# A change to a kernel

A Trainium2 kernel in raw Bass. Each change is traced through the code before it is run; then its result is given, and at the end why.

## The inputs

From the reference program:

~~~python
D_MODEL = 1024
BATCH = 1
SEQ = 512
DEPTH = 1
SSD_EXPAND = 2
SSD_D_INNER = SSD_EXPAND * D_MODEL
SSD_HEAD_DIM = 64
SSD_N_HEADS = SSD_D_INNER // SSD_HEAD_DIM
SSD_N_GROUPS = 4
SSD_D_STATE = 128
SSD_CONV = 4
SSD_CHUNK = 128
SSD_CONV_DIM = SSD_D_INNER + 2 * SSD_N_GROUPS * SSD_D_STATE
ATT_HEAD_DIM = 64
ATT_N_HEADS = D_MODEL // ATT_HEAD_DIM
ATT_N_KV = 4
ATT_WINDOW = 128
ATT_BLOCK = 128
ATT_SCALE = ATT_HEAD_DIM ** -0.5
ROPE_THETA = 500000.0
ROPE_DIM = ATT_HEAD_DIM // 4
MOE_N_GROUPS = 8
MOE_EXPERTS_PER_GROUP = 8
MOE_N_EXPERTS = MOE_N_GROUPS * MOE_EXPERTS_PER_GROUP
MOE_TOP_K = 2
MOE_D_FF = 256
MOE_BLOCK = 128
RMS_EPS = 1e-6
COL_Z = SSD_D_INNER
COL_XBC = SSD_CONV_DIM
COL_DT = SSD_N_HEADS
COL_Q = ATT_N_HEADS * ATT_HEAD_DIM
COL_K = ATT_N_KV * ATT_HEAD_DIM
COL_V = ATT_N_KV * ATT_HEAD_DIM
COL_GATE = D_MODEL
IN_COLS = COL_Z + COL_XBC + COL_DT + COL_Q + COL_K + COL_V + 2 * COL_GATE
DEPTH_2 = 2
N_META = 16
BLOCK_Q = 128
SB_HEADS = 16
EPS = 1e-6
def setup_inputs(seed=0):
    out = dict(first_inputs(seed))
    for name, value in second_inputs(seed + 1).items():
        if name != "x":
            out[name + "_2"] = value
    return out
def setup_inputs(seed=0):
    import zlib
    import numpy as np
    out = dict(_drawn_inputs(seed))
    spreads = {}
    factors = {'ssd_norm_g': 2.845,
     'q_norm_g': 8.0,
     'k_norm_g': 7.701,
     'sinks': 64.0,
     'b_router_group': 4.063,
     'b_router_expert': 4.328,
     'kv_norm_g_2': 2.823,
     'kv_k_norm_g_2': 6.59,
     'b_norm_g_2': 5.737,
     'b_q_norm_g_2': 5.703,
     'b_subln_g_2': 3.027}
    for name, (base, spread) in spreads.items():
        noise = np.random.default_rng([zlib.crc32(name.encode()), seed]).standard_normal(out[name].shape)
        drawn = base * np.exp(spread * noise) if base else spread * noise
        out[name] = __import__('jax').numpy.asarray(drawn.astype(out[name].dtype))
    for name, factor in factors.items():
        out[name] = (out[name] * factor).astype(out[name].dtype)
    return out
~~~

## The kernel

This version passes the check below. Parts that the changes do not touch are left out, as marked.

~~~python
import math
from contextlib import ExitStack
import numpy as np
import concourse.bass as bass
from concourse import mybir
F32 = mybir.dt.float32
F32R = mybir.dt.float32r
I32 = mybir.dt.int32
ACT = mybir.ActivationFunctionType
ALU = mybir.AluOpType
AX = mybir.AxisListType
SET_EXP_TANH, SET_EXP_LN, SET_TRIG, SET_SILU, SET_SIGMOID = 0, 6, 9, 18, 2
NEG = -1.0e30
T2 = 528
TILES2 = [(0, 128), (128, 256), (256, 384), (384, 512), (512, 528)]
HALVES2 = [(0, 264), (264, 528)]
LAST = [(16, T2)]
WHOLE = [(0, 512)]
COLS8 = [128 * i for i in range(8)]
# ... lines 20 to 27 left out
    def up(self, *key):
        self.n += 1
        if key:
            self.at[key] = self.n
        return self.sem, 1
# ... lines 33 to 36 left out
    def to(self, *key):
        return self.sem, self.at[key] if self.counted else 1
    def now(self):
        return self.sem, self.n
class Use:
    def __init__(self, ap):
        self.ap, self.sig, self.value, self.prior, self.frees = ap, None, 1, None, {}
# ... lines 44 to 48 left out
    def landed(self):
        return self.sig.sem if self.sig else None, self.value
    def free(self, sig, *key):
        inc = sig.up(*key)
        self.frees[id(sig)] = (sig.sem, sig.n)
        return inc
# ... lines 55 to 63 left out
    def take(self, *key):
        u, j = self.of(*key), self.i % len(self.aps)
        self.i += 1
        u.ap, u.prior, self.latest[j] = self.aps[j], self.latest[j], u
        if self.sems:
            u.sig = self.sems[j]
            u.again()
        return u
    def of(self, *key):
        if key not in self.found:
            self.found[key] = Use(self.aps[0])
        return self.found[key]
# ... lines 76 to 82 left out
        rows, cols = key
# ... lines 84 to 87 left out
class Part:
    def __init__(self, t):
        self.t, self.n, self.at = t, t.shape[1], 0
    def take(self, n):
        self.at += n
        assert self.at <= self.n, (self.at, self.n)
        return self.t[:, self.at - n:self.at]
    def tiles(self, k, n):
        return self.take(k * n).rearrange("p (k n) -> p k n", n=n)
    def ring(self, k, n):
        return [self.take(n) for _ in range(k)]
def bc(ap, n):
    return ap.unsqueeze(len(ap.shape)).to_broadcast([*ap.shape, n])
def bmid(ap, n):
    return ap.unsqueeze(1).to_broadcast([ap.shape[0], n, ap.shape[1]])
def const_parts():
# ... lines 104 to 112 left out
    rot = np.zeros((128, 128))
# ... lines 114 to 144 left out
    def cols(v):
        return np.ascontiguousarray(v.reshape(-1, 128).T)
# ... lines 147 to 163 left out
def build(nc, d, out):
    ctx = ExitStack()
    with ctx:
# ... lines 167 to 189 left out
        n0 = 8 * T2 + nconst + nsmall
# ... lines 191 to 203 left out
        def tiles(k, n):
            return alloc(k * n).rearrange("p (k n) -> p k n", n=n)
        def bufs(k, n):
            return [alloc(n) for _ in range(k)]
        BR, XR = ring(PB[0:4]), ring(PB[4:8])
        w_sems = [sig(f"w{i}_landed") for i in range(7)]
        R = tiles(8, T2)
        C = {}
# ... lines 212 to 225 left out
        def part(name, o, n, dt=F32):
            assert n0 + o + n <= NA, name
            return Part(nc.alloc_sbuf_tensor_at(name, [128, n], dt, offset=floor + 4 * o))
        def whole(ap):
            return ap.bitcast(F32)
# ... lines 231 to 248 left out
        PIECES, AT = [], {}
# ... lines 250 to 269 left out
        for kind, i in OUT_A + OUT_S:
# ... lines 271 to 273 left out
            else:
                view, c0 = {"s": (win, 6688), "a": (win, 7712), "ya": (wao, 0)}[kind]
# ... lines 276 to 290 left out
        def piece_parts(n):
            view, k0, nk, c0, nc_ = PIECES[n]
# ... lines 293 to 297 left out
        def load_pieces(e, first, last):
            for n in range(first, last):
                view, k0, nk, c0, nc_ = PIECES[n]
# ... lines 301 to 332 left out
                e.tensor_tensor(lo, x, whole(hi), ALU.subtract).then_inc(*raw(n).of(n).free(Q1.pool if pool else Q1.dve, "lo", n))
        def piece_done(n):
            return (Q1.pool if lo_on_pool(n) else Q1.dve).to("lo", n)
        def dense(e, n, o, x, first=True, last=True):
# ... lines 337 to 396 left out
            e.tensor_scalar(t1, t1, 3.1415925, -3.1415925, ALU.min, ALU.max).then_inc(*L.dve.up("turned"))
# ... lines 398 to 452 left out
                    e.tensor_tensor(XL[:, k, :], x.ap, whole(XH[:, k, :]), ALU.subtract).then_inc(*x.free(N1.dve, "lo", k))
# ... lines 454 to 458 left out
                e.tensor_tensor(XL[:, k, :], x.ap, whole(XH[:, k, :]), ALU.subtract).then_inc(*x.free(N1.pool, "lo", k))
# ... lines 460 to 462 left out
        X = Stage("xbc")
# ... lines 464 to 540 left out
                    e.tensor_copy(xbc_turned(j), b.ap[:, :].rearrange("p (c n) -> p c n", n=128)).then_inc(*b.free(X.dve, "turned", j))
# ... lines 542 to 684 left out
                    e.tensor_tensor(q.ap, b.ap[:, :], SIN, ALU.mult).then_inc(*b.free(K.dve, "sin", t - 2))
                    e.wait_ge(*K.dve.now())
                    e.wait_ge(*K.pool.to("cos", t - 2))
                    e.tensor_tensor(qkv_out(t - 2), x.ap, q.ap, ALU.add).then_inc(*x.free(K.dve, "rotated", t - 2))
# ... lines 689 to 703 left out
                e.tensor_tensor(x.ap, x.ap, COS, ALU.mult).then_inc(*K.pool.up("cos", t))
# ... lines 705 to 735 left out
        def cols(i, n):
            return slice(i * n, i * n + n)
# ... lines 738 to 741 left out
        def mix_pe(e):
# ... lines 743 to 747 left out
            for what, i in MIX:
# ... lines 749 to 795 left out
                if what == "a0":
                    n_, kv = ATT_UNITS[i]
                    w = 256 if n_ else 128
                    k0 = (n_ - 1) * 128 if n_ else 0
# ... lines 800 to 803 left out
                    for hh in range(2):
                        for bb in range(2):
                            pr, h = cols(bb, 64), kv * 4 + 2 * hh + bb
# ... lines 807 to 821 left out
                if what == "a2":
                    n_, kv = ATT_UNITS[i]
                    w = 256 if n_ else 128
                    nk = w // 128
# ... lines 826 to 1158 left out
                    e.tensor_tensor(M8[:, i, :], b.ap[:, :], t.ap, ALU.mult).then_inc(*b.free(O.dve, "first", i))
# ... lines 1160 to 1237 left out
                e.tensor_tensor(SQS, SQ2.of(0).ap, SQ2.of(1).ap, ALU.add).then_inc(*SQ2.of(0).free(E.pool, "sq", 1))
# ... lines 1239 to 1242 left out
                e.tensor_tensor(SQS, SQS, SQ2.of(k).ap, ALU.add).then_inc(*SQ2.of(k).free(E.pool, "sq", k))
# ... lines 1244 to 1253 left out
        def route_act(e):
# ... lines 1255 to 1265 left out
            for c in range(4):
                for q in range(2):
# ... lines 1268 to 1274 left out
                    e.activation(f.ap.rearrange("p (k n) -> p k n", n=64), bv, ACT.Copy,
                                 scale=RS4[:, c:c + 1]).then_inc(*b.free(E.act, "hT", c, q))
# ... lines 1277 to 1279 left out
        def route_pe(e):
            logits_pe(e, 7)
            def turned(c, q):
                b = BR.take("hT", c, q)
                for s, n in b.before:
                    e.wait_ge(s, n)
                for j in range(4):
                    m = e.transpose(b.ap[:, cols(j, 128)], R[:, q * 4 + j, 16 + 128 * c:144 + 128 * c], C["ident"])
                m.then_inc(*E.pe.up("hT", c, q))
# ... lines 1289 to 1628 left out
                    e.tensor_tensor(u.ap.rearrange("p (c n) -> p c n", n=128), bmid(C["ident"], 4), bc(v, 128),
                                    ALU.mult).then_inc(*B.pool.up("diag", i))
# ... lines 1631 to 1803 left out
        HH, HL = (part(f"x_{n}2", o, 8 * T2, F32R).tiles(8, T2) for n, o in (("hi", 0), ("lo", 20608)))
        WS = ring([part(f"split{i}", o, 2048, F32R).take(2048) for i, o in enumerate((24832, 26880, 28928))])
        KW = ring([part(f"keep{i}", 40064 + 1024 * i, 1024).take(1024) for i in range(5)], w_sems[0:5])
        ONE, TWO = 4224, 30976
# ... lines 1808 to 1811 left out
        wq, wkv, wqb, wao2, wbo = (d["a_w_qkv_2"][0], d["kv_w_2"], d["b_w_q_2"][0], d["a_w_o_2"][0], d["b_w_o_2"][0])
        wmi, wmo = ([d[n][i] for i in range(2)] for n in ("mlp_w_in_2", "mlp_w_out_2"))
        plan = []
        for p in range(4):
            plan += [(wq, 0, 8, o + 256 * p + x, 128, None) for o in (0, 1024) for x in (0, 128)]
            plan += [(wq, k0, 4, 2048 + 256 * p, 256, None) for k0 in (0, 4)]
        AT_WAO = len(plan)
        plan += [(wao2, 0, 8, c, 128, None) for c in COLS8]
        MLP_ORDER = [("in", 0), ("in", 1), ("out", 0), ("in", 2), ("out", 1), ("in", 3), ("out", 2), ("out", 3)]
        AT_MLP = [len(plan), 0]
        def mlp_plan(n):
            return [(wmi[n], 0, 8, 1024 * q + c, 128, None) if f == "in" else (wmo[n], 8 * q, 8, c, 128, None)
                    for f, q in MLP_ORDER for c in COLS8]
        plan += mlp_plan(0)
        AT_KVQ = len(plan)
        for p in range(4):
            plan += [(wkv, 0, 8, 256 * p + x, 128, C["kvg"]) for x in (0, 128)]
# ... lines 1829 to 1835 stand in the diff
        class Feed:
            def __init__(self):
                rings.append(self)
# ... lines 1839 to 1845 stand in the diff
            def v(a):
                return a.rearrange("p (k c) -> p k c", c=nc_)
            return v(x), v(w[:, 0:1024]), v(w[:, 1024:2048])
        def split_sp(e):
            for n in range(len(plan)):
                view, k0, nk, c0, nc_, gain = plan[n]
                if n == 0:
                    e.wait_ge(*B.pe.to("meta"))
                if n == 3:
                    e.wait_ge(*NA1.S.pe.to("tokens"))
# ... lines 1856 to 1861 left out
                e.dma_start(u.ap.rearrange("p (k c) -> p k c", c=nc_),
                            wview(view, k0, k0 + nk, c0, c0 + nc_)).then_inc(*u.landing())
        def split_hi(e, upto):
            while hi_feed.n < min(upto, len(plan)):
                n = hi_feed.n
                hi_feed.n += 1
                u, w, gain, nk = KW.of(n), WS.take(n), plan[n][5], plan[n][2]
                x, hi, lo = split_parts(n)
                for s, v in w.before:
                    e.wait_ge(s, v)
                if n == 0:
# ... lines 1873 to 1885 stand in the diff
            feed, sig_ = (lo_feed_dve, S.dve) if dve else (lo_feed_pool, S.pool)
            while feed.n < min(upto, len(plan)):
                n = feed.n
# ... lines 1889 to 1903 stand in the diff
        def linear_pe(e, Z, n, key, splits, ready=None, halves_=None):
            XH2, XL2 = halves_ or (HH, HL)
            u = WS.of(n)
            x, hi, lo = split_parts(n)
            bs = [BR.take(*key, h) for h in range(len(splits))]
            for b in bs:
                for s, v in b.before:
                    e.wait_ge(s, v)
            e.wait_ge(*split_done(n))
            for k in range(8):
                if ready:
                    for s, v in ready(k):
                        e.wait_ge(s, v)
                for b, (n0, n1) in zip(bs, splits):
                    o = b.ap[:, 0:n1 - n0]
                    e.matmul(o, hi[:, k, :], XH2[:, k, n0:n1], start=k == 0, stop=False, skip_group_check=True)
                    e.matmul(o, hi[:, k, :], XL2[:, k, n0:n1], start=False, stop=False, skip_group_check=True)
                    m = e.matmul(o, lo[:, k, :], XH2[:, k, n0:n1], start=False, stop=k == 7, skip_group_check=True)
            m.then_inc(*u.free(Z.pe, *key))
        class Raw:
            def __init__(self, name, gains, n0, sq, sums, made):
                self.S, self.gains, self.n0, self.SQ, self.sums, self.made = Stage(name), gains, n0, ring(sq), sums, made
            def hi(self, e, k):
                e.wait_ge(*self.made(k))
                x, y = R[:, k, self.n0:T2], HH[:, k, self.n0:T2]
                if self.gains is None:
                    e.activation(y, x, ACT.Copy).then_inc(*self.S.act.up("hi", k))
                else:
                    e.activation(y, x, ACT.Copy, scale=self.gains[:, k:k + 1]).then_inc(*self.S.act.up("hi", k))
            def square(self, e, k):
# ... lines 1934 to 1937 left out
                e.activation(q.ap[:, self.n0:T2], R[:, k, self.n0:T2], ACT.Square).then_inc(*self.S.act.up("sq", k))
            def lo(self, e, k):
                e.wait_ge(*self.made(k))
                e.wait_ge(*self.S.act.to("hi", k))
                x, y, z = R[:, k, self.n0:T2], whole(HH[:, k, self.n0:T2]), HL[:, k, self.n0:T2]
                if self.gains is None:
                    e.tensor_tensor(z, x, y, ALU.subtract).then_inc(*self.S.dve.up("lo", k))
                else:
                    e.scalar_tensor_tensor(out=z, in0=x, scalar=self.gains[:, k:k + 1], in1=y, op0=ALU.mult,
                                           op1=ALU.subtract).then_inc(*self.S.dve.up("lo", k))
            def add(self, e, k):
# ... lines 1949 to 1953 left out
                first = a.ap if a else self.sums
                e.tensor_tensor(self.sums[:, at], first[:, at], q.ap[:, at], ALU.add).then_inc(*q.free(self.S.pool, "sum", k))
# ... lines 1956 to 1971 left out
            def roots_act(self, e, splits, tiles, power):
# ... lines 1973 to 1979 left out
                for i, (t0, t1) in enumerate(tiles):
                    e.activation(RST[0:t1 - t0, i:i + 1], b.ap[0:t1 - t0, i:i + 1], ACT.Ln, bias=C["eps"][0:t1 - t0, :],
                                 scale=1.0 / 1024).then_inc(*b.free(self.S.act))
# ... lines 1983 to 1990 left out
        QS, KS, OS = P1.tiles(8, T2), P1.tiles(8, T2), P1.tiles(8, T2)
        VS = P2.tiles(5, 1024)
        OSH, OSL = (part(f"a_{n}", o, 8 * T2, F32R).tiles(8, T2) for n, o in (("hi", ONE), ("lo", ONE + 8 * T2)))
# ... lines 1994 to 2006 left out
        for step in range(39):
# ... lines 2008 to 2043 left out
        def atta_pe(e):
            for what, i in ATTA:
# ... lines 2046 to 2069 left out
                if what == "z":
# ... lines 2071 to 2083 left out
                    for j, (a, ks, b, c) in enumerate(scored(i)):
                        hp, par = hs[a]
                        pr = cols(par, 64)
# ... lines 2087 to 2177 left out
        def atta_dve(e):
            for what, i in ATTA:
# ... lines 2180 to 2182 left out
                    e.tensor_tensor(OSL[:, k, :], OS[:, k, :], whole(OSH[:, k, :]), ALU.subtract).then_inc(*OA.dve.up("lo", k))
                if what == "lin":
                    p, j = i
                    split_lo(e, atta_weights(p, j) + (2 if j < 4 else 3), True)
                    if j < 4:
# ... lines 2188 to 2190 left out
                        for h, (n0, n1) in enumerate(HALVES2):
                            b = BR.of("qk", p, j, h)
                            O_, scale = (QS, 0.125) if j < 2 else (KS, 1.0)
# ... lines 2194 to 2226 left out
                    e.tensor_tensor(OSL[:, k, :], OS[:, k, :], whole(OSH[:, k, :]), ALU.subtract).then_inc(*OA.pool.up("lo", k))
# ... lines 2228 to 2276 left out
        def mlp_stage(layer, splits, raw, after):
            HB_ = [[part(f"hidden{layer}{n}{i}", o, 8 * T2, F32R).tiles(8, T2) for n, o in (("h", oh), ("l", ol))]
# ... lines 2279 to 2281 left out
            Z = Stage(f"mlp{layer}")
            order = [(f, q, i, AT_MLP[layer] + 8 * j + i) for j, (f, q) in enumerate(MLP_ORDER) for i in range(8)]
            def pe(e):
                for f, q, i, n in order:
# ... lines 2286 to 2296 left out
                    e.wait_ge(*split_done(n))
                    yh, yl = HB_[q % 2]
# ... lines 2299 to 2308 left out
            def act(e):
                for f, q, i, n in order:
                    split_hi(e, n + 2)
                    if f == "in":
                        yh, yl = HB_[q % 2]
# ... lines 2314 to 2316 left out
                        for h, (n0, n1) in enumerate(splits):
# ... lines 2318 to 2322 left out
                            e.activation(yh[:, i, n0:n1], x.ap[:, 0:n1 - n0], ACT.Copy).then_inc(*Z.act.up("hi", q, i, h))
# ... lines 2324 to 2326 left out
                        after.hi(e, i - 1)
                        after.square(e, i - 1)
                if after:
                    after.hi(e, 7)
# ... lines 2331 to 2336 stand in the diff
                            b, x = BR.of("in", layer, q, i, h), RX.of(q, i, h)
                            xa = x.ap[:, 0:n1 - n0]
                            e.wait_ge(*Z.act.to("relu", q, i, h))
                            e.tensor_tensor(xa, xa, b.ap[:, 0:n1 - n0], ALU.mult).then_inc(*b.free(Z.dve, "square", q, i, h))
                    else:
                        e.wait_ge(*Z.pe.to("out", q, i))
                        if q == i == 0:
                            e.wait_ge(*raw.S.act.to("roots"))
                        ts = [TX_.take(q, i, h) for h in range(len(splits))]
                        for h, (n0, n1) in enumerate(splits):
# ... lines 2347 to 2358 left out
            def pool(e):
                for f, q, i, n in order:
                    split_lo(e, n + 2, False)
                    if f == "in":
                        yh, yl = HB_[q % 2]
                        for h, (n0, n1) in enumerate(splits):
                            x = RX.of(q, i, h)
                            e.wait_ge(*Z.act.to("hi", q, i, h))
                            e.tensor_tensor(yl[:, i, n0:n1], x.ap[:, 0:n1 - n0], whole(yh[:, i, n0:n1]),
                                            ALU.subtract).then_inc(*x.free(Z.pool, "lo", q, i, h))
# ... lines 2369 to 2374 left out
        PNB = part("squares_b", ONE + 8 * T2, 3 * T2)
        NB = Raw("normb", None, 0, PNB.ring(2, T2), PNB.take(T2), lambda k: Z0.dve.to("x", 3, k))
        Z0 = mlp_stage(0, HALVES2, NM0, NB)
        P1, P2 = part("attention2", ONE, 16384), part("attention2_", TWO, 9088)
        QD, KD, OD = P1.tiles(8, T2), P1.tiles(8, T2), P1.tiles(8, T2)
        VD = P2.tiles(5, 1024)
        ODH, ODL = (part(f"b_{n}", o, 8 * T2, F32R).tiles(8, T2) for n, o in (("hi", ONE), ("lo", ONE + 8 * T2)))
        SCD = ring(P1.ring(3, 2 * T2))
        HX2, HQ2 = ring(P2.ring(4, 264)), ring(P2.ring(6, 264))
        WTD = ring(P2.ring(2, 640))
        sm = P2.take(16)
        LAM_INIT = 0.8 - 0.6 * math.exp(-0.3)
        NLAM, SUBG = sm[:, 2:3], sm[:, 3:4]
# ... lines 2388 to 2396 stand in the diff
            e.tensor_tensor(LB, lam4[:, :, 0, :], lam4[:, :, 1, :], ALU.mult).then_inc(*LM.dve.up())
            e.wait_ge(*LM.dve.now())
            e.tensor_reduce(out=sm[:, 0:2], in_=LB, op=ALU.add, axis=AX.X).then_inc(*LM.dve.up("lam"))
            e.wait_ge(*LM.act.to("lam"))
            e.tensor_tensor(NLAM, sm[:, 1:2], sm[:, 0:1], ALU.subtract).then_inc(*LM.dve.up())
            e.tensor_scalar(SUBG, C["subg"], 1.0 - LAM_INIT, None, ALU.mult).then_inc(*LM.dve.up())
            e.wait_ge(*LM.dve.now())
            e.tensor_scalar(NLAM, NLAM, -LAM_INIT, None, ALU.add).then_inc(*LM.dve.up("nlam"))
        program.append((None, normb_act, normb_dve, None, None))
# ... lines 2406 to 2416 stand in the diff
            return ((KD if j < 2 else QD)[:, 2 * p + j % 2, :], C["kkg"] if j < 2 else C["qqg"])
        def unit(i):
            hh, q = i // 4, i % 4
            kl = 144 + 128 * q
# ... lines 2421 to 2427 stand in the diff
                    n = attb_weights(p, j)
                    if j < 4:
                        linear_pe(e, PD, n, ("qkb", p, j), HALVES2, normed(NB) if p == j == 0 else None)
                        if p == j == 0:
                            NB.sums_pe(e, HALVES2, TILES2)
                    else:
# ... lines 2434 to 2438 left out
                        e.wait_ge(*split_done(n))
                        e.wait_ge(*split_done(n + 1))
# ... lines 2441 to 2447 left out
                        m.then_inc(*WS.of(n).free(PD.pe, "v", p, ti))
                        WS.of(n + 1).frees.update(WS.of(n).frees)
                    for h in range(2):
                        if 0 <= j - 2 < 4:
# ... lines 2452 to 2454 left out
                            e.wait_ge(*PD.dve.to("normed", p, j - 2, h))
                            e.matmul(b.ap[:, 0:264], C["rot"], HX2.of(p, j - 2, h).ap, start=True, stop=True).then_inc(*PD.pe.up("rot", p, j - 2, h))
                    for h in range(2):
                        if 0 <= j - 1 < 4:
# ... lines 2459 to 2461 left out
                            e.wait_ge(*PD.act.to("sq", p, j - 1, h))
                            e.matmul(b.ap[:, 0:264], C["blk"], HQ2.of(p, j - 1, h).ap, start=True, stop=True).then_inc(*PD.pe.up("blk", p, j - 1, h))
                if what == "c0":
                    hh, q, q0, kl, spans = unit(i)
                    if i % 8 == 0:
                        e.wait_ge(*PD.dve.to("rotated", i // 8, 3, 1))
                        e.wait_ge(*PD.act.to("v", i // 8, 3))
                        e.wait_ge(*PD.dve.to("v", i // 8, 4))
                    for a in range(2):
                        pr = cols(a, 64)
                        for h, (k0, k1) in enumerate(spans):
# ... lines 2473 to 2480 stand in the diff
                    for g, ks in enumerate(groups(q)):
                        b = XR.take("turn", i, g)
                        for s, v in b.before:
                            e.wait_ge(s, v)
                        e.wait_ge(*DA2.dve.to("mix", i))
                        for k in ks:
                            n = 16 if k == q + 1 else 128
                            c = (k - ks[0]) * 128
                            m = e.transpose(b.ap[0:n, c:c + 128], x[:, k * 128:k * 128 + n], C["ident"])
                        m.then_inc(*SCD.of(i).free(DA2.pe, "turn", i, g))
                if what == "c2":
                    hh, q, q0, kl, spans = unit(i)
                    b, w = BR.take("ov", i), WTD.of(i)
                    for s, v in b.before:
                        e.wait_ge(s, v)
                    e.wait_ge(*DA2.act.to("turned", i))
                    for k in range(q + 2):
# ... lines 2498 to 2514 stand in the diff
                    if j >= 4 and j % 2:
                        b, r = BR.of("vb", p, j - 4), ksize(j - 4)
                        e.wait_ge(*PD.pe.to("v", p, j - 4))
                        e.activation(VD[0:r, j - 4, cols(p, 256)], b.ap[0:r, 0:256], ACT.Copy, scale=RST[0:r, j - 4:j - 3]).then_inc(*b.free(PD.act, "v", p, j - 4))
                    if 0 <= j - 1 < 4:
                        for h in range(2):
                            b, q = XR.of("blkb", p, j - 1, h), HQ2.of(p, j - 1, h)
                            e.wait_ge(*PD.pe.to("blk", p, j - 1, h))
                            e.activation(q.ap, b.ap[:, 0:264], ACT.Ln, bias=C["eps"]).then_inc(*b.free(PD.act))
                            e.wait_ge(*PD.act.now())
                            e.activation(q.ap, q.ap, ACT.Exp, scale=-0.5).then_inc(*PD.act.up("rs", p, j - 1, h))
                    if j < 4:
                        for h in range(2):
                            x, q = HX2.of(p, j, h), HQ2.take(p, j, h)
                            for s, v in q.before:
                                e.wait_ge(s, v)
                            e.wait_ge(*PD.dve.to("cp", p, j, h))
                            e.activation(q.ap, x.ap, ACT.Square).then_inc(*PD.act.up("sq", p, j, h))
                if what == "c0":
                    hh, q, q0, kl, spans = unit(i)
                    x = SCD.take(i)
                    for s, v in x.before:
                        e.wait_ge(s, v)
                    for h, (k0, k1) in enumerate(spans):
# ... lines 2539 to 2545 stand in the diff
                        e.activation(y, y, ACT.Exp, bias=v[:, 2 + a:3 + a], accum_out=v[:, 4 + a:5 + a]).then_inc(*DA2.act.up("exp", i))
                if what == "c1":
                    hh, q, q0, kl, spans = unit(i)
                    w = WTD.take(i)
                    for s, v in w.before:
                        e.wait_ge(s, v)
                    for g, ks in enumerate(groups(q)):
                        b = XR.of("turn", i, g)
                        full = len([k for k in ks if k < q + 1]) * 128
                        e.wait_ge(*DA2.pe.to("turn", i, g))
                        if full:
# ... lines 2557 to 2585 stand in the diff
                        b, r = BR.of("vb", p, j - 4), ksize(j - 4)
                        e.wait_ge(*PD.pe.to("v", p, j - 4))
# ... lines 2588 to 2609 stand in the diff
                            b, x = BR.of("qkb", p, j, h), HX2.take(p, j, h)
                            for s, v in x.before:
                                e.wait_ge(s, v)
                            e.tensor_tensor(x.ap, b.ap[:, 0:264], RSB[:, n0:n1], ALU.mult).then_inc(*b.free(PD.dve, "cp", p, j, h))
                if what == "c0":
                    hh, q, q0, kl, spans = unit(i)
                    u, vec = SCD.of(i), VCD.take(i)
                    x, v = u.ap, vec.ap
                    for s, n in u.before + vec.before:
                        e.wait_ge(s, n)
                    for h, (k0, k1) in enumerate(spans):
                        b = XR.of("score", i, 1, h)
# ... lines 2622 to 2635 stand in the diff
                    e.tensor_tensor(v[:, 5:6], v[:, 5:6], NLAM, ALU.mult).then_inc(*DA2.dve.up())
                    e.tensor_scalar(x[:, 0:kl], x[:, 0:kl], v[:, 4:5], None, ALU.mult).then_inc(*DA2.dve.up())
                    e.wait_ge(*DA2.dve.now())
                    e.scalar_tensor_tensor(out=x[:, 0:kl], in0=x[:, T2:T2 + kl], scalar=v[:, 5:6], in1=x[:, 0:kl],
                                           op0=ALU.mult, op1=ALU.add).then_inc(*vec.free(DA2.dve, "mix", i))
                if what == "c2":
                    hh, q, q0, kl, spans = unit(i)
# ... lines 2643 to 2691 stand in the diff
                    NM1.lo(e, i - 1)
            NM1.lo(e, 7)
        program.append((outb_pe, outb_act, outb_dve, outb_pool, None))
        Z1 = mlp_stage(1, LAST, NM1, None)
        OUT = part("result", ONE, 4096).tiles(4, 1024)
# ... lines 2697 to 2707 left out
        def result_act(e):
            for c in range(4):
                b = BR.of("result", c, 1)
                e.wait_ge(*FIN.pe.to(c, 1))
                e.activation(OUT[:, c, 512:1024], b.ap[:, :], ACT.Copy).then_inc(*b.free(FIN.act, c))
# ... lines 2713 to 2729 left out
        for part in range(5):
# ... lines 2731 to 2741 left out
def host_arrays(i):
    cp, c2 = const_parts(), const2_parts()
# ... lines 2744 to 2768 left out
~~~

## The check

Each version is built for the chip and then run in the instruction-level simulator with its race detector on. The run must end, and the outputs must be finite and agree with the reference within bounds. A version can fail by a data race, a semaphore race, a deadlock, NaN or inf, wrong values, a read of memory that it has not written, or a refusal by the build. The simulator fills memory that was never written with NaN and refuses most reads of bytes that still belong to an earlier tile.

## Change 1, to the kernel above

~~~diff
--- before.py
+++ after.py
@@ -1829,7 +1829,7 @@
             plan += [(wqb, 0, 8, 256 * p + x, 128, C["bng"]) for x in (0, 128)]
             plan += [(wkv, k0, 4, 1024 + 256 * p, 256, C["kvg"]) for k0 in (0, 4)]
         AT_WBO = len(plan)
-        plan += [(wbo, 0, 8, c, 128, None) for c in COLS8]
+        plan += [(wbo, k0, 4, 256 * c, 256, None) for k0 in (0, 4) for c in range(4)]
         AT_MLP[1] = len(plan)
         plan += mlp_plan(1)
         S = Stage("split")
@@ -1839,7 +1839,7 @@
                 self.restart()
             def restart(self):
                 self.n = 0
-        hi_feed, lo_feed_dve, lo_feed_pool = Feed(), Feed(), Feed()
+        hi_feed, lo_feed_dve, lo_feed_pool, gain_feed = Feed(), Feed(), Feed(), Feed()
         def split_parts(n):
             view, k0, nk, c0, nc_, gain = plan[n]
             x, w = KW.of(n).ap, WS.of(n).ap
@@ -1873,13 +1873,20 @@
                     e.wait_ge(*F.dve.to("x", 31))
                 if n == 1:
                     e.wait_ge(*B.pe.to("yk", 7, 1))
-                e.wait_ge(*u.landed())
                 if gain is None:
-                    e.activation(hi, x, ACT.Copy).then_inc(*S.act.up("hi", n))
+                    e.wait_ge(*u.landed())
                 else:
-                    k0 = plan[n][1]
-                    for k in range(nk):
-                        e.activation(hi[:, k, :], x[:, k, :], ACT.Copy, scale=gain[:, k0 + k:k0 + k + 1]).then_inc(*S.act.up("hi", n))
+                    e.wait_ge(*S.dve.to("gain", n))
+                e.activation(hi, x, ACT.Copy).then_inc(*S.act.up("hi", n))
+        def split_gain(e, upto):
+            while gain_feed.n < min(upto, len(plan)):
+                n = gain_feed.n
+                gain_feed.n += 1
+                view, k0, nk, c0, nc_, gain = plan[n]
+                if gain is not None:
+                    e.wait_ge(*KW.of(n).landed())
+                    x = split_parts(n)[0]
+                    e.tensor_tensor(x, x, bc(gain[:, k0:k0 + nk], nc_), ALU.mult).then_inc(*S.dve.up("gain", n))
         def on_dve(n):
             return plan[n][5] is not None or AT_WAO <= n < AT_MLP[0] or plan[n][2] == 4
         def split_lo(e, upto, dve):
@@ -1889,15 +1896,10 @@
                 feed.n += 1
                 if on_dve(n) != dve:
                     continue
-                u, gain, nk, k0 = KW.of(n), plan[n][5], plan[n][2], plan[n][1]
+                u = KW.of(n)
                 x, hi, lo = split_parts(n)
                 e.wait_ge(*S.act.to("hi", n))
-                if gain is None:
-                    e.tensor_tensor(lo, x, whole(hi), ALU.subtract).then_inc(*u.free(sig_, "lo", n))
-                else:
-                    for k in range(nk):
-                        e.scalar_tensor_tensor(out=lo[:, k, :], in0=x[:, k, :], scalar=gain[:, k0 + k:k0 + k + 1],
-                                               in1=whole(hi[:, k, :]), op0=ALU.mult, op1=ALU.subtract).then_inc(*u.free(sig_, "lo", n))
+                e.tensor_tensor(lo, x, whole(hi), ALU.subtract).then_inc(*u.free(sig_, "lo", n))
         def split_done(n):
             return (S.dve if on_dve(n) else S.pool).to("lo", n)
         program.append((None, None, None, None, split_sp))
@@ -2331,6 +2333,7 @@
                     after.square(e, 7)
             def dve(e):
                 for f, q, i, n in order:
+                    split_gain(e, n + 4)
                     split_lo(e, n + 2, True)
                     if f == "in":
                         for h, (n0, n1) in enumerate(splits):
@@ -2388,9 +2391,13 @@
         LB = SCD.aps[0][:, 0:128].rearrange("p (a n) -> p a n", a=2)
         VCD = ring(P2.ring(3, 8))
         LM = Stage("lambda")
+        MASK2 = part("mask2", 46240, 256, F32R).tiles(2, 128)
+        IDENT2, NEG2 = MASK2[:, 0, :], MASK2[:, 1, :]
         def normb_act(e):
             e.wait_ge(*LM.dve.to("lam"))
             e.activation(sm[:, 0:2], sm[:, 0:2], ACT.Exp).then_inc(*LM.act.up("lam"))
+            for y, x in ((IDENT2, C["ident"]), (NEG2, C["amask"][:, 128:256])):
+                e.activation(y, x, ACT.Copy).then_inc(*LM.act.up("mask"))
         def normb_dve(e):
             lam4 = C["lam"].rearrange("p (a b n) -> p a b n", a=2, b=2)
             e.wait_ge(*Z0.dve.to("x", 3, 7))
@@ -2406,11 +2413,19 @@
         PD = Stage("qkvb")
         DA2 = Stage("diff")
         ATTB = [("lin", (0, j)) for j in range(9)]
-        for step in range(37):
-            ATTB += [(f, step - lag) for f, lag in (("c4", 5), ("c3", 4), ("c2", 3), ("c1", 2), ("c0", 0)) if 0 <= step - lag < 32]
+        PARTS = (24, 25, 26, 28, 29, 30, 32, 33)
+        for step in range(39):
+            def units(*lags):
+                return [(f, step - lag) for f, lag in lags if 0 <= step - lag < 32 and (f[0] == "c" or (step - lag) % 4 == 3)]
+            ATTB += units(("h3", 7), ("h1", 6), ("c2", 3), ("c1", 2), ("c0", 0))
             p, n = step // 8, step % 8
             if p < 3:
                 ATTB += [("lin", (p + 1, j)) for j in ([n] if n < 7 else [7, 8])]
+            if step in PARTS:
+                ATTB.append(("first", PARTS.index(step)))
+            if step in (34, 37):
+                ATTB.append(("second", range(4, 6) if step == 34 else range(6, 7)))
+            ATTB += units(("h0", 4), ("h2", 6), ("ce", 0))
         def attb_weights(p, j):
             return AT_KVQ + 6 * p + min(j, 4)
         def turned(p, j):
@@ -2421,7 +2436,23 @@
             return hh, q, 16 + 128 * q, kl, [(0, kl)] if q < 3 else HALVES2
         def groups(q):
             return [range(q + 2)] if q < 3 else [range(4), [4]]
+        def head_squares(i):
+            return QD[:, i // 4, 0:512]
+        def head_roots(i):
+            return KD[:, i // 4, 0:512]
+        def outb_product(e, b, i, ks):
+            k0 = ks.start // 4 * 4
+            x, hi, lo = split_parts(AT_WBO + k0 + i // 2)
+            c = cols(i % 2, 128)
+            for k in ks:
+                e.wait_ge(*OB_.pool.to("lo", k))
+                yh, yl = ODH[:, k, 16:T2], ODL[:, k, 16:T2]
+                e.matmul(b.ap[:, :], hi[:, k - k0, c], yh, start=k == k0, stop=False, skip_group_check=True)
+                e.matmul(b.ap[:, :], hi[:, k - k0, c], yl, start=False, stop=False, skip_group_check=True)
+                m = e.matmul(b.ap[:, :], lo[:, k - k0, c], yh, start=False, stop=k == k0 + 3, skip_group_check=True)
+            return m
         def attb_pe(e):
+            e.wait_ge(*LM.act.to("mask"))
             for what, i in ATTB:
                 if what == "lin":
                     p, j = i
@@ -2473,8 +2504,11 @@
                             b = XR.take("score", i, a, h)
                             for s, v in b.before:
                                 e.wait_ge(s, v)
-                            e.matmul(b.ap[:, 0:k1 - k0], QD[pr, hh, q0:q0 + 128], KD[pr, hh, k0:k1],
-                                     start=True, stop=True).then_inc(*DA2.pe.up("score", i, a, h))
+                            m = e.matmul(b.ap[:, 0:k1 - k0], QD[pr, hh, q0:q0 + 128], KD[pr, hh, k0:k1],
+                                         start=True, stop=k1 < kl, skip_group_check=True)
+                            if k1 == kl:
+                                m = e.matmul(b.ap[:, kl - 128 - k0:kl - k0], IDENT2, NEG2, start=False, stop=True, skip_group_check=True)
+                            m.then_inc(*DA2.pe.up("score", i, a, h))
                 if what == "c1":
                     hh, q, q0, kl, spans = unit(i)
                     x = SCD.of(i).ap
@@ -2498,17 +2532,31 @@
                         r = 16 if k == q + 1 else 128
                         m = e.matmul(b.ap[:, 0:128], VD[0:r, k, cols(hh, 128)], w.ap[0:r, cols(k, 128)], start=k == 0, stop=k == q + 1)
                     m.then_inc(*w.free(DA2.pe, "out", i))
-                if what == "c3" and i % 4 == 3:
+                if what == "h1":
                     b = BR.take("headnorm", i)
                     for s, v in b.before:
                         e.wait_ge(s, v)
                     e.wait_ge(*DA2.act.to("sq", i))
-                    e.matmul(b.ap[:, :], C["ones"], SCD.of("norm", i).ap[:, 0:512], start=True, stop=True).then_inc(*DA2.pe.up("sum", i))
+                    e.matmul(b.ap[:, :], C["ones"], head_squares(i), start=True, stop=True).then_inc(*DA2.pe.up("sum", i))
+                if what == "first":
+                    b = BR.take("oa", "b", i)
+                    for s, v in b.before:
+                        e.wait_ge(s, v)
+                    e.wait_ge(*split_done(AT_WBO + i // 2))
+                    outb_product(e, b, i, range(0, 4)).then_inc(*WS.of(AT_WBO + i // 2).free(OB_.pe, "first", i))
+                if what == "second":
+                    for j in range(4):
+                        if i.start == 4:
+                            b = XR.take("ob", j)
+                            for s, v in b.before:
+                                e.wait_ge(s, v)
+                            e.wait_ge(*split_done(AT_WBO + 4 + j // 2))
+                        outb_product(e, XR.of("ob", j), j, i)
         def attb_act(e):
             for what, i in ATTB:
                 if what == "lin":
                     p, j = i
-                    split_hi(e, attb_weights(p, j) + (2 if j < 4 else 3))
+                    split_hi(e, attb_weights(p, j) + 3)
                     if p == j == 0:
                         NB.roots_act(e, HALVES2, TILES2, -0.5)
                         e.wait_ge(*NB.S.act.now())
@@ -2539,7 +2587,9 @@
                         b = XR.of("score", i, 0, h)
                         e.wait_ge(*DA2.pe.to("score", i, 0, h))
                         e.activation(x.ap[:, k0:k1], b.ap[:, 0:k1 - k0], ACT.Copy, scale=0.125).then_inc(*b.free(DA2.act, "scores", i))
-                    v = VCD.of(i).ap
+                if what == "ce":
+                    hh, q, q0, kl, spans = unit(i)
+                    x, v = SCD.of(i), VCD.of(i).ap
                     e.wait_ge(*DA2.dve.to("max", i))
                     for a in range(2):
                         y = x.ap[:, a * T2:a * T2 + kl]
@@ -2557,29 +2607,27 @@
                             e.activation(w.ap[:, 0:full], b.ap[:, 0:full], ACT.Copy).then_inc(*b.free(DA2.act, "turned", i))
                         if ks[-1] == q + 1:
                             e.activation(w.ap[0:16, cols(q + 1, 128)], b.ap[0:16, full:full + 128], ACT.Copy).then_inc(*b.free(DA2.act, "turned", i))
-                if what == "c3" and i % 4 == 3:
-                    hh, u = i // 4, SCD.take("norm", i)
-                    x, y = u.ap[:, 0:512], u.ap[:, T2:T2 + 512]
-                    for s, v in u.before:
-                        e.wait_ge(s, v)
+                if what == "h0":
+                    for a in range(2):
+                        e.wait_ge(*DA2.pe.to("score", i, a, 1))
                     e.wait_ge(*DA2.dve.to("out", i))
-                    e.activation(x, OD[:, hh, 16:T2], ACT.Square).then_inc(*DA2.act.up("sq", i))
-                    b = BR.of("headnorm", i)
+                    e.activation(head_squares(i), OD[:, i // 4, 16:T2], ACT.Square).then_inc(*DA2.act.up("sq", i))
+                if what == "h2":
+                    b, y = BR.of("headnorm", i), head_roots(i)
                     e.wait_ge(*DA2.pe.to("sum", i))
                     e.activation(y, b.ap[:, :], ACT.Ln, bias=C["eps"], scale=1.0 / 128).then_inc(*b.free(DA2.act))
                     e.wait_ge(*DA2.act.now())
                     e.activation(y, y, ACT.Exp, scale=-0.5).then_inc(*DA2.act.up("rs", i))
-                if what == "c4" and i % 4 == 3:
+                if what == "first":
+                    split_hi(e, AT_WBO + i // 2 + 3)
+                if what == "h3":
                     hh = i // 4
                     e.wait_ge(*DA2.dve.to("head", hh))
-                    for a in range(2):
-                        e.wait_ge(*DA2.pe.to("score", i, a, 1))
                     e.activation(ODH[:, hh, 16:T2], OD[:, hh, 16:T2], ACT.Copy).then_inc(*OB_.act.up("hi", hh))
         def attb_dve(e):
             for what, i in ATTB:
                 if what == "lin":
                     p, j = i
-                    split_lo(e, attb_weights(p, j) + (2 if j < 4 else 3), True)
                     if p == j == 0:
                         e.wait_ge(*NB.S.act.to("roots"))
                     if j >= 4 and j % 2 == 0:
@@ -2588,22 +2636,27 @@
                         e.tensor_scalar(VD[0:r, j - 4, cols(p, 256)], b.ap[0:r, 0:256], RST[0:r, j - 4:j - 3], None, ALU.mult).then_inc(*b.free(PD.dve, "v", p, j - 4))
                     if 0 <= j - 2 < 4:
                         for h, (n0, n1) in enumerate(HALVES2):
-                            b, x, q = XR.of("rotb", p, j - 2, h), HX2.of(p, j - 2, h), HQ2.of(p, j - 2, h)
-                            out_, g = turned(p, j - 2)
+                            b, q = XR.of("rotb", p, j - 2, h), HQ2.of(p, j - 2, h)
                             e.wait_ge(*PD.pe.to("rot", p, j - 2, h))
                             if p == 0 and j == 2:
                                 e.wait_ge(*d_cs2.to(0))
                             e.tensor_tensor(q.ap, b.ap[:, 0:264], SIN2[:, n0:n1], ALU.mult).then_inc(*b.free(PD.dve, "sin", p, j - 2, h))
-                            e.wait_ge(*PD.dve.now())
-                            e.wait_ge(*PD.pool.to("cos", p, j - 2, h))
-                            e.tensor_tensor(out_[:, n0:n1], x.ap, q.ap, ALU.add).then_inc(*x.free(PD.dve, "rotated", p, j - 2, h))
-                            q.frees.update(x.frees)
                     if 0 <= j - 1 < 4:
                         for h in range(2):
                             x, q = HX2.of(p, j - 1, h), HQ2.of(p, j - 1, h)
                             e.wait_ge(*PD.act.to("rs", p, j - 1, h))
                             e.scalar_tensor_tensor(out=x.ap, in0=x.ap, scalar=turned(p, j - 1)[1], in1=q.ap,
                                                    op0=ALU.mult, op1=ALU.mult).then_inc(*PD.dve.up("normed", p, j - 1, h))
+                    split_gain(e, attb_weights(p, j) + 4)
+                    if 0 <= j - 2 < 4:
+                        out_, g = turned(p, j - 2)
+                        for h, (n0, n1) in enumerate(HALVES2):
+                            x, q = HX2.of(p, j - 2, h), HQ2.of(p, j - 2, h)
+                            e.wait_ge(*PD.dve.to("sin", p, j - 2, h))
+                            e.wait_ge(*PD.pool.to("cos", p, j - 2, h))
+                            e.tensor_tensor(out_[:, n0:n1], x.ap, q.ap, ALU.add).then_inc(*x.free(PD.dve, "rotated", p, j - 2, h))
+                            q.frees.update(x.frees)
+                    split_lo(e, attb_weights(p, j) + 3, True)
                     if j < 4:
                         e.wait_ge(*PD.pe.to("qkb", p, j))
                         for h, (n0, n1) in enumerate(HALVES2):
@@ -2622,14 +2675,18 @@
                         e.wait_ge(*DA2.pe.to("score", i, 1, h))
                         e.tensor_scalar(x[:, T2 + k0:T2 + k1], b.ap[:, 0:k1 - k0], 0.125, None, ALU.mult).then_inc(*b.free(DA2.dve))
                     xv = x.rearrange("p (a n) -> p a n", a=2)
-                    dg = xv[:, :, kl - 128:kl]
                     e.wait_ge(*DA2.act.to("scores", i))
                     e.wait_ge(*DA2.dve.now())
-                    e.tensor_tensor(dg, dg, bmid(C["amask"][:, 128:256], 2), ALU.add).then_inc(*DA2.dve.up())
-                    e.wait_ge(*DA2.dve.now())
-                    e.tensor_reduce(out=v[:, 0:2], in_=xv[:, :, 0:kl], op=ALU.max, axis=AX.X).then_inc(*DA2.dve.up())
-                    e.wait_ge(*DA2.dve.now())
-                    e.tensor_scalar(v[:, 2:4], v[:, 0:2], -1.0, None, ALU.mult).then_inc(*DA2.dve.up("max", i))
+                    e.tensor_reduce(out=v[:, 2:4], in_=xv[:, :, 0:kl], op=ALU.max, axis=AX.X, negate=True).then_inc(*DA2.dve.up("max", i))
+                if what == "first":
+                    split_lo(e, AT_WBO + i // 2 + 3, True)
+                    b, r = BR.of("oa", "b", i), R[:, i, 16:T2]
+                    e.wait_ge(*OB_.pe.to("first", i))
+                    e.tensor_tensor(r, r, b.ap[:, :], ALU.add).then_inc(*b.free(OB_.dve, "first", i))
+                if what == "ce":
+                    hh, q, q0, kl, spans = unit(i)
+                    vec, x = VCD.of(i), SCD.of(i).ap
+                    v = vec.ap
                     e.wait_ge(*DA2.act.to("exp", i))
                     e.reciprocal(v[:, 4:6], v[:, 4:6]).then_inc(*DA2.dve.up())
                     e.wait_ge(*DA2.dve.now())
@@ -2643,49 +2700,60 @@
                     b = BR.of("ov", i)
                     e.wait_ge(*DA2.pe.to("out", i))
                     e.tensor_copy(OD[:, hh, q0:q0 + 128], b.ap[:, 0:128]).then_inc(*b.free(DA2.dve, "out", i))
-                if what == "c3" and i % 4 == 3:
-                    hh, u = i // 4, SCD.of("norm", i)
+                if what == "h3":
+                    hh = i // 4
                     e.wait_ge(*DA2.act.to("rs", i))
-                    e.scalar_tensor_tensor(out=OD[:, hh, 16:T2], in0=OD[:, hh, 16:T2], scalar=SUBG, in1=u.ap[:, T2:T2 + 512],
-                                           op0=ALU.mult, op1=ALU.mult).then_inc(*u.free(DA2.dve, "head", hh))
+                    e.scalar_tensor_tensor(out=OD[:, hh, 16:T2], in0=OD[:, hh, 16:T2], scalar=SUBG, in1=head_roots(i),
+                                           op0=ALU.mult, op1=ALU.mult).then_inc(*DA2.dve.up("head", hh))
         def attb_pool(e):
             for what, i in ATTB:
-                if what == "c4" and i % 4 == 3:
+                if what == "h3":
                     hh = i // 4
                     e.wait_ge(*OB_.act.to("hi", hh))
                     e.tensor_tensor(ODL[:, hh, 16:T2], OD[:, hh, 16:T2], whole(ODH[:, hh, 16:T2]), ALU.subtract).then_inc(*OB_.pool.up("lo", hh))
                 if what == "lin" and 0 <= i[1] - 2 < 4:
                     for h, (n0, n1) in enumerate(HALVES2):
                         x = HX2.of(i[0], i[1] - 2, h)
-                        e.wait_ge(*PD.dve.to("sin", i[0], i[1] - 2, h))
+                        e.wait_ge(*PD.pe.to("rot", i[0], i[1] - 2, h))
                         e.tensor_tensor(x.ap, x.ap, COS2[:, n0:n1], ALU.mult).then_inc(*PD.pool.up("cos", i[0], i[1] - 2, h))
         program.append((attb_pe, attb_act, attb_dve, attb_pool, None))
         OB_ = Stage("outb")
-        WBO = [(i, AT_WBO + i) for i in range(8)]
         PM1 = part("squares_n", TWO, 3 * T2)
         NM1 = Raw("normm1", C["mg"][:, 8:16], 16, PM1.ring(2, T2), PM1.take(T2), lambda k: OB_.dve.to("x", k))
+        def outb_bank(i):
+            return (XR if i < 4 else BR).of("ob", i)
         def outb_pe(e):
-            for i, n in WBO:
-                linear_pe(e, OB_, n, ("ob", i), LAST, (lambda k: [OB_.pool.to("lo", k)]) if i == 0 else None, (ODH, ODL))
+            for i in range(8):
+                n = AT_WBO + 4 + i // 2
+                if i < 4:
+                    m = outb_product(e, outb_bank(i), i, range(7, 8))
+                else:
+                    b = BR.take("ob", i)
+                    for s, v in b.before:
+                        e.wait_ge(s, v)
+                    e.wait_ge(*split_done(n))
+                    m = outb_product(e, b, i, range(4, 8))
+                m.then_inc(*WS.of(n).free(OB_.pe, "ob", i))
         def outb_act(e):
             e.wait_ge(*DA2.pe.to("out", 31))
-            for i, n in WBO:
-                split_hi(e, n + 2)
+            for i in range(8):
+                split_hi(e, AT_WBO + 4 + i // 2 + 3)
                 if i:
                     NM1.hi(e, i - 1)
                     NM1.square(e, i - 1)
             NM1.hi(e, 7)
             NM1.square(e, 7)
         def outb_pool(e):
-            for i, n in WBO:
-                split_lo(e, n + 2, False)
+            for i in range(8):
+                split_lo(e, AT_WBO + 4 + i // 2 + 3, False)
                 if i > 1:
                     NM1.add(e, i - 1)
             NM1.add(e, 7)
         def outb_dve(e):
-            for i, n in WBO:
-                split_lo(e, n + 2, True)
-                b, r = BR.of("ob", i, 0), R[:, i, 16:T2]
+            for i in range(8):
+                split_lo(e, AT_WBO + 4 + i // 2 + 3, True)
+                b, r = outb_bank(i), R[:, i, 16:T2]
+                e.wait_ge(*OB_.dve.to("first", i))
                 e.wait_ge(*OB_.pe.to("ob", i))
                 e.tensor_tensor(r, r, b.ap[:, :], ALU.add).then_inc(*b.free(OB_.dve, "x", i))
                 if i:
~~~

### Trace

1. Inventory, in diff order.
 - `plan` for wbo: eight [8 k × 128] pieces become `(k0, c)` pieces of 4 k × 256 columns.
 - `gain_feed` and `split_gain`: DVE multiplies gained pieces in place in KW. `split_hi` waits `gain` for them. `split_lo` is one subtract.
 - mlp `dve`: adds `split_gain(e, n + 4)`.
 - `MASK2` at 46240, 256 words F32R, is filled by `normb_act`.
 - `ATTB`: new items h0..h3, ce, first, second.
 - `head_squares`/`head_roots` live in QD/KD. `outb_product` is added.
 - attb_pe: mask matmul into the score bank, `first` in BR, `second` in four XR banks.
 - attb_act/dve: lookahead +3, reordered rope, negated max, ce split off.
 - attb_pool: `cos` waits `PD.pe "rot"` instead of `PD.dve "sin"`.
 - outb_*: only the remainder of the product.

2. Are the wbo indices right? The pieces are WBO+0..3 for k 0-3 and WBO+4..7 for k 4-7. `split_parts(AT_WBO + k0 + i // 2)` with `k0 = ks.start // 4 * 4` gives WBO+0 for i=0, WBO+3 for i=7 and WBO+7 for i=7, k 7. `cols(i % 2, 128)` picks the half of 256. 1024/256 = 4 k rows, and the index is `k - k0`. The calls range(4,6), range(6,7), range(7,8) give start at k=4 only and stop at k=7 only. The indices hold.

3. Can the gain feed deadlock? By mlp0 item n=KVQ-1 DVE has gained KVQ..KVQ+2. KW has 5 slots, so KVQ+2 needs lo(KVQ-3), which pool issued earlier. Middle: act at lin(p,j) wants hi(w+2), so gain(w+2), issued by DVE at lin(p,j-1) through `+ 4`. The edge is lin(p+1,0): hi up to 6p+8 needs gain(6p+8), not issued by lin(p,8), whose limit is 6p+7. DVE issues it in its own lin(p+1,0), where the j-1 and j-2 blocks are empty, and the c0 ahead of it waits on act only for earlier items. WS slots of 6p+7 and 6p+8 are those of 6p+4 and 6p+5, freed by the PE at lin(p,8), which is ahead. No cycle forms.

4. Are KW accesses ordered? DVE waits `KW.of(n).landed()`, writes x; act waits `S.dve.to("gain", n)`, reads x; DVE waits `hi`, reads x and frees. The next DMA waits for that free, so the slot's semaphore cannot advance past the waited value. The broadcast is [128,nk] to [128,nk,nc_], the same shape as x. That is ordered and legal.

5. Wbo splits: `first` i=0 asks hi up to WBO+2, using the slots of the last v pieces. i=2 asks WBO+3, slot of WBO+0, freed by `first` 0 and 1. i=4 asks WBO+4, i=6 asks WBO+5. `second` at step 34 waits for WBO+4 and WBO+5, so both exist. outb i=0 asks +6 (slot of +3, freed at `first` 7), i=2 asks +7 (slot of +4, freed by ob 1). PE ob 0 and 1 need neither. This chain runs.

6. Does anything take XR while four `ob` sums are open? The last c0 is at step 31 and the last c1 at step 33. From 34 on only c2 (`BR.take("ov")`) and h1 (`BR.take("headnorm")`) take banks, both in BR. Readiness of lo: hh=3 is at step 22 (before 24), hh=5 at step 30 (before 34), hh=6 at step 34 (before 37), hh=7 at step 38 (before outb). Nothing is clobbered.

7. QD/KD aliasing: P1 begins at ONE, so QD is the ODH region and KD the ODL region. h0 waits `score i,a,1` for both a and `out i`, then writes QD[:,hh]. The PE reads it, h2 waits `sum` and writes KD[:,hh]. DVE waits `rs`, act waits `head` and writes ODH, pool waits `hi` and writes ODL. The `first` item adds to R after NB's readers: DVE waited for `roots`, which follows the square sums. Each reuse has its wait.

8. Mask matmul: q=3 gives kl=528, k0=264, columns 136:264. q=0 gives columns 16:144. I.T @ NEG2 is the mask in the same orientation, added before ×0.125. By name `NEG` is -1e30 (the amask construction is left out), so it becomes -1.25e29 and exp still gives 0. start=True comes only from the score matmul, over the same 128 partitions, so by the Trainium skill's PSUM page the second matmul adds. `LM.act.to("mask")` is waited once by the PE. Whether 46240..46496 fits under NA and is otherwise unused rests on left-out lines.

9. ce: act waits `max`, DVE waits `exp`. SCD has 3 slots; c0 of i takes the slot of i-3, whose `turn` came at step i-1. `negate=True` writes -max straight into v[:, 2:4]. This holds.

10. Rope on pool. The old wait was `PD.dve.to("sin", ...)`; the new one is `PD.pe.to("rot", ...)`. Which orderings went with the old one? The x hazard: PE rot reads x and waits for `normed`, so pool's write of x remains ordered. The table hazard: pool reads `COS2[:, n0:n1]`. The only printed wait for the tables is DVE's `if p == 0 and j == 2: e.wait_ge(*d_cs2.to(0))`, placed before `sin`. Previously pool's first `cos` stood behind `sin`, and so behind that DMA.

11. Does the new chain carry it some other way? Trip p=0, j=2, h=0: pool waits rot(0,0,0). PE's rot waits `normed` (0,0,0), which DVE issued in item lin(0,1). DVE reaches `d_cs2` only in lin(0,2), after that, and itself after rot(0,0,0). So DVE's wait on `d_cs2` is not in rot's history. `attb_pool` is printed whole and has no `d_cs2` wait; h3 items come later. For h=1 the chain is rot(0,0,1) and `normed`(0,0,1), equally earlier.

12. Could pool be ordered behind the load by another route? The Trainium skill's DMA page says completion is not FIFO per issuing engine and only the full semaphore count shows that data landed. The load's issue is in left-out lines, as are a few pool lines of the MLP and of `Raw.add`. A hidden wait there is possible, but the guarded first use on DVE at j=2 suggests this is where the load is first collected. The pool read of COS2 has lost its visible ordering against the DMA write. The load has probably landed in time, so values would be right and only the race detector would object.

13. Weighing: indices, rings, aliases and the feed all close. Space for MASK2 is an unseen residual. The first fault to be met is expected to be the unordered pool read of COS2 in lin(0,2), reported as a data race against the table's DMA, on every schedule unless a left-out line waits for it.

Verdict before the run: it fails with a data race (chance of passing: 27 in 100).

### Result

The version passed the check.

## Why change 1 passed

A near version deadlocked:

~~~text
DeadlockException: Deadlock detected!
simulate(): machine quiescent with 64 timeline(s) still parked — deadlock:
  core 0 I-14393: parked on SemWait { wait: SyncWait { sync_type: semaphore, id: 179, ant_name: Some("split_dve"), wait_mode: sem_ge_imm, wait_value: Some(22), wait_reg: None }, receive_overhead_ns: 29 }
  core 0 I-144
~~~

From that version to this one:

~~~diff
--- before.py
+++ after.py
@@ -2334,5 +2334,5 @@
             def dve(e):
                 for f, q, i, n in order:
-                    split_gain(e, n + 3)
+                    split_gain(e, n + 4)
                     split_lo(e, n + 2, True)
                     if f == "in":
~~~

The tightest place is the hand-over from the first MLP to attention. Write K for AT_KVQ. At lin (0,0) `attb_act` first runs `split_hi(e, attb_weights(p, j) + 3)`, which waits for the gain of K+2, and only afterwards `NB.roots_act(...)`. At the same item `attb_dve` first waits `NB.S.act.to("roots")` and reaches its own `split_gain` later. The gain of K+2 must therefore be issued before attention. The last MLP item is n = K-1, and `split_gain(e, n + 4)` covers K+2 there.

With `n + 3` the MLP stops at K+1. Act then waits for a gain that DVE would issue only after the roots, and DVE waits for roots that act would issue only after that gain. The code decides this.

The message fits by count. `split_dve` has 16 increments before K (eight four-row wq pieces, eight wao pieces). Then come gain K (17), gain K+1 (18) and lo K (19). In `attb_dve` gain K+2 and K+3 would be 20 and 21, and lo K+1 would be 22. A wait for 22 fits the PE's `split_done` at lin (0,1), and also the reload of the KW slot that lo K+1 frees; either would be a victim of the cycle. The message names no engine for it.

The trace in hindsight. Steps 10 to 13 made the forecast. They took `e.wait_ge(*d_cs2.to(0))` on DVE to be the only thing that orders the COS2 load before pool's first read. The missing DVE wait in the new chain was traced correctly, but no printed line shows which bytes `d_cs2.to(0)` covers or where COS2 is loaded. The run reported no race; what orders the read is not printed, and the pass settles nothing about the chip. Step 13 did allow for a left-out line that waits, but still made the race its verdict.

Step 3 checked the feed at a middle trip and at lin(p+1,0), then closed with "No cycle forms". Its statement that the last MLP item covers K+2 is right, but it never showed why that is necessary. It skipped lin (0,0), the one item where DVE waits for act's roots ahead of `split_gain` while act runs `split_hi` ahead of the roots. Setting those two printed prefixes side by side would have shown that K+2 is needed and that no piece is to spare.

To carry over. When a feed is divided between two engines with different lookaheads, check the first item of each new stage: every piece the consumer asks for before its own signal must have been issued by the producer before it waits on that signal.
